# A change to a kernel

A Trainium2 kernel in raw Bass. Each change is traced through the code before it is run; then its result is given, and at the end why.

## The inputs

From the reference program:

~~~python
D_MODEL = 1024
BATCH = 1
SEQ = 256
DEPTH = 1
DEC_BATCH = 8
DEC_SEQ = 4
PAST_LEN = 256
PAGE_SIZE = 128
HEAD_DIM = 64
N_MIXERS = 4
MIX_W = D_MODEL
GROUP_W = MIX_W // N_MIXERS
H_A = GROUP_W // HEAD_DIM
H_B = GROUP_W // HEAD_DIM
H_C = GROUP_W // HEAD_DIM
H_D = GROUP_W // HEAD_DIM
LORA_W = 64
LORA_A = 64
LORA_G = 128
A_PROJ = 3 * GROUP_W + LORA_W + LORA_A + LORA_G
B_PROJ = 3 * GROUP_W + H_B
C_PROJ = 2 * GROUP_W
D_PROJ = 3 * GROUP_W
IN_W = A_PROJ + B_PROJ + C_PROJ + D_PROJ
IN_SPLITS = (A_PROJ, A_PROJ + B_PROJ, A_PROJ + B_PROJ + C_PROJ)
CHUNK = 128
Q_BLOCK = 128
DIL_PATTERNS = ((128, 1), (512, 4), (2048, 16))
DIL_MAX_WINDOW = 2048
N_MEM = 256
CA_HEADS = 4
CA_HEAD_DIM = D_MODEL // CA_HEADS
CA_W = CA_HEADS * CA_HEAD_DIM
PEER_HEADS = 8
PEER_DK = 256
N_KEYS = 128
N_EXPERTS = N_KEYS * N_KEYS
PEER_TOPK = 16
PEER_BLOCK = 128
FORGET_BIAS = 3.0
NORM_EPS = 1e-6
GN_EPS = 64e-5
NEG_INF = -1e30
kernel_name = "hybrid_rwkv7_fox_sgu_dilated_peer_step"
~~~

The reference program's inputs, by name, type and shape:

~~~text
x_prompt: float32 [1, 256, 1024]
x_sample: float32 [8, 4, 1024]
mem_prompt: float32 [1, 256, 1024]
state_a_wkv: float32 [1, 8, 4, 64, 64]
state_a_shift: float32 [1, 8, 1024]
cache_b_k: float32 [1, 20, 128, 4, 64]
cache_b_v: float32 [1, 20, 128, 4, 64]
cache_b_logf: float32 [1, 20, 128, 4]
cache_d_k: float32 [1, 8, 256, 4, 64]
cache_d_v: float32 [1, 8, 256, 4, 64]
cache_mem_k: float32 [1, 8, 256, 4, 256]
cache_mem_v: float32 [1, 8, 256, 4, 256]
page_table: int32 [8, 2]
norm_g: float32 [1, 3, 1024]
w_in: float32 [1, 1024, 3076]
b_f: float32 [1, 4]
a_mu: float32 [1, 1024]
a_w0: float32 [1, 256]
a_w2: float32 [1, 64, 256]
a_a0: float32 [1, 256]
a_a2: float32 [1, 64, 256]
a_g2: float32 [1, 128, 256]
a_kk: float32 [1, 256]
a_ka: float32 [1, 256]
a_rk: float32 [1, 4, 64]
a_lnw: float32 [1, 256]
a_lnb: float32 [1, 256]
c_lng: float32 [1, 256]
c_lnb: float32 [1, 256]
c_ws: float32 [1, 4, 128, 128]
c_bs: float32 [1, 4, 128]
out_g: float32 [1, 1024]
w_out: float32 [1, 1024, 1024]
ca_mem_g: float32 [1, 1024]
ca_wq: float32 [1, 1024, 1024]
ca_wk: float32 [1, 1024, 1024]
ca_wv: float32 [1, 1024, 1024]
ca_wo: float32 [1, 1024, 1024]
peer_wq: float32 [1, 1024, 2048]
peer_keys: float32 [1, 8, 2, 128, 128]
peer_u: float32 [1, 16384, 1024]
peer_v: float32 [1, 16384, 1024]
final_g: float32 [1024]
~~~

## The kernel

This version passes the check below. Parts that the changes do not touch are left out, as marked.

~~~python
from contextlib import ExitStack
import concourse.bass as bass
import numpy as np
from concourse import mybir
ALU = mybir.AluOpType
ACT = mybir.ActivationFunctionType
F32 = mybir.dt.float32
I32 = mybir.dt.int32
U32 = mybir.dt.uint32
X = mybir.AxisListType.X
P = 128
D = 1024
KC = D // P
T = 256
B, Q = 8, 4
TS = B * Q
N = T + TS
TILES = [(0, P), (P, P), (T, TS)]
# ... lines 19 to 23 left out
CH = 32
HEADS, TOPK, NK = 8, 16, 128
# ... lines 26 to 28 left out
BLOCKS = (
    [("w_in", 256 * i, 256, "F") for i in range(6)]
    + [("w_in", 1536, 260, "T"), ("w_in", 1796, 256, "F"), ("w_in", 2052, 256, "T"),
       ("w_in", 2308, 256, "F"), ("w_in", 2564, 256, "F"), ("w_in", 2820, 256, "T")]
    + [("ca_wk", 256 * i, 256, "F") for i in range(4)]
    + [("ca_wv", 256 * i, 256, "T") for i in range(4)]
    + [("w_out", 256 * i, 256, "T") for i in range(4)]
    + [("ca_wq", 256 * i, 256, "F") for i in range(4)]
    + [("ca_wo", 256 * i, 256, "T") for i in range(4)]
    + [("peer_wq", 256 * i, 256, "F") for i in range(8)]
# ... lines 39 to 44 stand in the diff
BQ, BK, CU, DQ, DK = 8, 10, 12, 14, 16
TBV, TLF, TCV, TDV, TW = 0, 256, 260, 516, 772
def linear_units():
    units, last = [], []
    for b, (name, c0, n, form) in enumerate(BLOCKS):
# ... lines 50 to 55 left out
UNITS, LAST = linear_units()
# ... lines 57 to 61 left out
def constants():
# ... lines 63 to 98 left out
        mult = sum(((off >= 0) & (off <= w) & (off % d == 0)) * 1.0 for w, d in DIL)
# ... lines 100 to 107 left out
    cols["iota16"] = np.tile(np.arange(16.0), (P, 1))
# ... lines 109 to 111 left out
    where, at = {}, 0
# ... lines 113 to 116 left out
CONST, CONST_AT = constants()
# ... lines 118 to 124 left out
class Steps:
# ... lines 126 to 128 left out
    def sem(self, name):
        if name not in self.sems:
            self.sems[name] = self.new(name)
            self.order.setdefault(name, [])
        return self.sems[name]
    def inc(self, name, step=None):
        s = self.sem(name)
        self.order[name].append(step)
        return s, 1
    def at(self, name, step):
        s = self.sem(name)
        order = self.known.get(name)
        return s, 1 if order is None else order.index(step) + 1
    def now(self, name):
        return self.sem(name), len(self.order[name])
# ... lines 144 to 151 stand in the diff
    put("const", CONST.shape[1])
    put("cols", NCOLS)
    put("xT", KC, N)
    put("W", RING, KC, WCOLS)
    put("YT", KC, N)
# ... lines 157 to 164 left out
    at[0] = base
    put("hT", 18, N)
    put("hTok", 3, TW)
    at[0] = max(at[0], norms_end)
# ... lines 169 to 200 left out
    end, at[0] = at[0], mix
# ... lines 202 to 218 left out
    mix2, at[0] = at[0], mix
    put("SQ", KC, N)
    put("RS", 4, N)
    at[0] = mix2
    assert at[0] <= nc.sbuf_usable_end, at[0]
    at[0] = max(at[0], end)
    at[0] = base
    put("X1", 3, D)
    put("XN", 3, D)
    put("gr", 3, D)
    peer = at[0]
    put("hX", KC, N)
    put("QX", B, KC, 32)
    put("MK", KC, MEM)
    put("MV", 2, D)
    put("MR", 4, KC * MEM)
    put("SCx", 2, 256)
    put("PTx", 2, 2, P)
    put("SSx", 256)
    put("PTy", 2, P)
    put("softx", 64)
# ... lines 240 to 251 stand in the diff
    put("cur2", 2, NK)
    put("cand", TOPK, TOPK)
    put("cand2", TOPK, TOPK)
    put("eq", 2, TOPK, TOPK)
    put("ts", 2, TOPK)
    put("ti", 2, TOPK, dt=U32)
    put("tif", 2, TOPK)
    put("bj", 2, TOPK, dt=U32)
# ... lines 260 to 270 stand in the diff
    with ctx:
        S = Steps(lambda n: ctx.enter_context(nc.semaphore(n)), steps_known)
        M = sbuf_map(nc)
        PS = ctx.enter_context(nc.psum_tensor("ps", [P, 8, 512], F32))
        block = ctx.enter_context(nc.Block())
        program(nc, io, S, M, PS, block)
    return S.order
def program(nc, io, S, M, PS, block):
    inc, at, now = S.inc, S.at, S.now
    def cst(name, rows=P, cols=None):
        a, n = CONST_AT[name]
        return M["const"][0:rows, a:a + (cols or n)]
    def col(name, chunk, p0=0, p1=P):
# ... lines 284 to 288 left out
    xT, W, YT, stat, stage = M["xT"], M["W"], M["YT"], M["stat"], M["stage"]
# ... lines 290 to 296 left out
    rT, kT, vT = hT[:, 0:2, :], hT[:, 2:4, :], hT[:, 4:6, :]
    ORDER = (
        [("lin", b) for b in range(12)] + [("rw_pre", 0), ("lin", 12), ("rw_kk", 0), ("lin", 13), ("lin", 14),
         ("rw_vec", 0), ("rw_tile", 0), ("rw_tile", 1), ("rw_scan", 0), ("rw_tile", 2), ("rw_sample", 0), ("rw_out", 0)]
        + [("lf", 0), ("lin", 15), ("lin", 16), ("lin", 17), ("attn", 0), ("sgu", 0), ("lin", 18), ("lin", 19),
# ... lines 302 to 311 stand in the diff
    def peer_tiles():
        return ((0, 0, 8), (1, 8, 8), (2, 16, 2))
    AUNITS = [(BQ, BK, TBV, 2, h, qb) for h in range(4) for qb in range(2)] \
        + [(DQ, DK, TDV, 6, h, qb) for h in range(4) for qb in range(2)]
    NA = len(AUNITS)
    SC, PT, LFU, lf, soft = (M[k] for k in ("SC", "PT", "LFU", "lf", "soft"))
# ... lines 318 to 321 left out
        for par in range(2):
# ... lines 323 to 343 left out
    def _(sp):
        sp.dma_start(M["x"][:, 0, :], io["x_all"][0:P, :]).then_inc(S.sem("x0_in"), 16)
        sp.dma_start(M["cols"][:], io["cols"]).then_inc(S.sem("cols_in"), 16)
        sp.dma_start(M["const"][:], io["const"]).then_inc(S.sem("const_in"), 16)
        sp.dma_start(M["x"][:, 1, :], io["x_all"][P:T, :]).then_inc(S.sem("x1_in"), 16)
        sp.dma_start(M["x"][0:TS, 2, :], io["x_all"][T:N, :]).then_inc(S.sem("x2_in"), 16)
        for t in range(2):
            sp.dma_start(M["xm"][:, t, :], io["mem_prompt"][t * P:(t + 1) * P, :]).then_inc(S.sem(f"xm{t}_in"), 16)
        def load_block(b):
            name, c0, n, _ = BLOCKS[b]
            if b >= RING:
                sp.wait_ge(S.sem("pe_lin"), LAST[b - RING])
            sp.dma_start(W[:, b % RING, :, 0:n], io[name].rearrange("(k p) n -> p k n", p=P)[:, :, c0:c0 + n])\
                .then_inc(S.sem(f"w{b % RING}_in"), 16)
# ... lines 358 to 364 left out
        for a, n, name in ((0, GW, "c_lng"), (GW, GW, "c_lnb"), (2 * GW, 4, "b_f")):
            sp.dma_start(M["rows"][:, a:a + n], io[name].to_broadcast([P, n])).then_inc(S.sem("rows_in"), 16)
        for b in range(3, 20):
            load_block(b)
        sp.wait_ge(*at("act_lin", ("unit", LAST[11])))
        n_out = 0
        for name, src in (("o_bk", hT[:, BK:BK + 2, :]), ("o_dk", hT[:, DK:DK + 2, :]),
                          ("o_tok0", hTok[:, 0, :]), ("o_tok1", hTok[:, 1, :]), ("o_tok2", hTok[0:TS, 2, :])):
            sp.dma_start(io[name], src).then_inc(S.sem("out_sp"), 16)
# ... lines 374 to 380 left out
        sp.wait_ge(*at("dve_y", "a"))
# ... lines 382 to 389 left out
        sp.wait_ge(*at("dve_sg", ("v", 2)))
# ... lines 391 to 396 left out
        for t, (t0, m) in enumerate(TILES):
            sp.dma_start(X1[0:m, t, :], io["x_all"][t0:t0 + m, :]).then_inc(S.sem("X1_in"), 16)
        for r in range(3):
            sp.dma_start(gr[:, r, :], io["gains"][r:r + 1, :].to_broadcast([P, D])).then_inc(S.sem("gr_in"), 16)
        sp.dma_start(MK[:], io["o_memk"].rearrange("(c p) m -> p c m", p=P)).then_inc(S.sem("mk_in"), 16)
        sp.dma_start(MV[:], io["o_memv"].rearrange("(k p) n -> p k n", p=P)).then_inc(S.sem("mv_in"), 16)
        for b in range(23, 28):
            load_block(b)
        for i in range(2 * B):
            if i >= 4:
# ... lines 407 to 416 stand in the diff
        for t, (t0, m) in enumerate(TILES):
            sp.wait_ge(*at("dve_fin", ("y", t)))
            sp.dma_start(io["o_y"][t0:t0 + m, :], X1[0:m, t, :]).then_inc(S.sem("out_sp"), 16)
        sp.wait_ge(S.sem("out_sp"), 16 * (n_out + 8))
    @block.tensor
    def _(pe):
        mm, tr = nc.tensor.matmul, nc.tensor.transpose
        npose = [0]
        def transposes(kind, t, src, m, done):
            for half in range(2):
# ... lines 427 to 431 left out
                ins.then_inc(*inc(done, npose[0]))
# ... lines 433 to 437 left out
        def linear(b, src="xT"):
            name, c0, n, form = BLOCKS[b]
            pe.wait_ge(S.sem(f"w{b % RING}_in"), 16 * (b // RING + 1))
            w = W[:, b % RING, :, :]
            for u in range(LAST[b - 1] if b else 0, LAST[b]):
                _, cc, nn, t = UNITS[u]
                if u >= 2:
                    dve, count = EVAC[u - 2]
                    pe.wait_ge(S.sem("dve_lin" if dve else "act_lin"), count)
                a = M[src]
                for k in range(KC):
# ... lines 449 to 451 left out
                    else:
                        t0, m = TILES[t]
                        ins = mm(PS[0:m, u % 2, 0:nn], a[:, k, t0:t0 + m], w[:, k, 0:nn],
                                 start=k == 0, stop=k == KC - 1)
                ins.then_inc(*inc("pe_lin", ("unit", u + 1)))
# ... lines 457 to 482 left out
        def rw_tile(t):
            t0, m = TILES[t]
# ... lines 485 to 562 left out
            for i, par, c, h, ph in heads():
                mm(PS[ph, 4, c * m:(c + 1) * m], TOK[0:m, 3, hs(h)], a4t(i), start=True, stop=False,
                   skip_group_check=True)
                ins = mm(PS[ph, 4, c * m:(c + 1) * m], U0n[0:m, hs(h)], a3t(i), start=False, stop=True,
                         skip_group_check=True)
# ... lines 568 to 570 left out
            for cc in range(4):
                bank = (2, 3, 6, 7)[cc]
                rows = slice(CH * cc, CH * cc + CH)
# ... lines 574 to 591 left out
        def rw_sample():
            hs = lambda h: slice(h * HD, (h + 1) * HD)
            pe.wait_ge(*at("dve_rw", ("T", 2)))
            for c in range(2):
                pe.wait_ge(*at("pool_rw", ("x", c)))
                for par in range(2):
                    h, ph, fs = 2 * c + par, slice(HD * par, HD * par + HD), slice(HD * par, HD * par + HD)
                    mm(PS[ph, 2 + c, :], WA[0:TS, 0, hs(h)], XB[:, :, fs], start=True, stop=True,
                       skip_group_check=True)
                    mm(PS[ph, 6 + c, :], TOK[0:TS, 2, hs(h)], XV[:, :, fs], start=True, stop=False,
                       skip_group_check=True)
                    ins = mm(PS[ph, 6 + c, :], TOK[0:TS, 1, hs(h)], XU[:, :, fs], start=False, stop=True,
                             skip_group_check=True)
# ... lines 605 to 631 left out
        def attn():
            for s in range(NA + 2):
                if s < NA:
                    u = s
                    qc, kc, _, _, h, qb = AUNITS[u]
# ... lines 637 to 644 left out
                    if fox:
                        pe.wait_ge(*at("dve_at", ("lfu", u)))
                        ins = mm(ps[:, 0:P], LFU[:, u % 2, 0, :], lstr, start=False, stop=qb == 0,
                                 skip_group_check=True)
                        if qb:
                            ins = mm(ps[:, 0:w], LFU[:, u % 2, 1, :], ones_lstr, start=False, stop=True,
                                     skip_group_check=True)
# ... lines 652 to 659 left out
                if s >= 2:
                    u = s - 2
                    _, _, vc, _, h, qb = AUNITS[u]
# ... lines 663 to 670 left out
        def sgu():
            for t, (t0, m) in enumerate(TILES):
# ... lines 673 to 677 left out
                for i, par, c, h, ph in heads():
                    ins = mm(PS[ph, 2 + t % 2, c * m:(c + 1) * m], VL[0:m, t, h * HD:(h + 1) * HD],
                             M["wm"][:, h, :] if t < 2 else M["wm4"][:, h, :], start=True, stop=True,
                             skip_group_check=True)
                ins.then_inc(*inc("pe_sg", t))
        def sattn():
            for g, (kc, vc) in enumerate(((BK, TBV), (DK, TDV))):
                ps = PS[:, 2 + g, :]
                if g == 0:
# ... lines 687 to 692 left out
                    mm(ps[:, 0:PAST + TS], M["LFN"][:], cst("lf_new_r", TS), start=False, stop=False,
                       skip_group_check=True)
                else:
                    pe.wait_ge(S.sem("dk_in"), 16)
                for b in range(B):
                    rows = slice(32 * (b // 2), 32 * (b // 2) + 32)
# ... lines 699 to 731 left out
        def norm(i):
            for t, (t0, m) in enumerate(TILES):
                pe.wait_ge(*at("dve_nx", (i, t)))
                for half in range(2):
                    bank = 2 + 2 * t + half
                    for j in range(4):
                        k = 4 * half + j
# ... lines 739 to 744 stand in the diff
                if s < nu:
                    h, qb = CUNITS[s]
                    if s == 0:
                        pe.wait_ge(*at("act_lin", ("unit", LAST[27])))
                        pe.wait_ge(S.sem("mk_in"), 16)
                    else:
                        if s >= 2:
                            pe.wait_ge(*at("act_cx", ("p", s - 2)))
# ... lines 753 to 756 left out
                if 1 <= s <= nu:
                    u = s - 1
                    pe.wait_ge(*at("dve_cx", ("p", u)))
                    if u >= 2:
                        pe.wait_ge(*at("act_cx", ("pt", u - 2)))
# ... lines 762 to 764 left out
                if s >= 2:
                    u = s - 2
                    h, qb = CUNITS[u]
                    pe.wait_ge(*at("act_cx", ("pt", u)))
# ... lines 769 to 778 left out
        def scross(_):
            pe.wait_ge(*at("pool_cx", "q"))
            for b in range(B):
                rows = slice(32 * (b // 2), 32 * (b // 2) + 32)
                pe.wait_ge(S.sem(f"mr{b % 4}_in"), 16 * (b // 4 + 1))
# ... lines 784 to 791 left out
            pe.wait_ge(*at("act_cx", "pts"))
            pe.wait_ge(*at("dve_cx", ("o", len(CUNITS) - 1)))
            for b in range(B):
                pe.wait_ge(S.sem(f"mr{b % 4}_in"), 16 * ((b + B) // 4 + 1))
                for c in range(KC):
                    a = b * 16 + c // 2 * Q
                    for kt in range(2):
                        ins = mm(PS[:, 6, (c * B + b) * Q:(c * B + b + 1) * Q],
# ... lines 800 to 829 stand in the diff
                    pe.wait_ge(S.sem("act_dg"), it * TOPK + k + 1)
                    for half in range(2):
                        ins = mm(PS[:, 2 + 2 * t + half, :], dg[:, k % 4, :], VR[:, k % NR, half * 512:(half + 1) * 512],
                                 start=False, stop=False, skip_group_check=True)
                    ins.then_inc(S.sem("v_free"), 1)
            for t, it0, n in peer_tiles():
                if t < 2:
                    with pe.Fori(0, n // 2) as i:
                        for j in range(2):
                            rounds(t, i * 2 + (it0 + j), j)
                else:
                    for j in range(n):
                        rounds(t, it0 + j, j)
            pe.wait_ge(*at("dve_fin", "copy"))
            for half in range(2):
# ... lines 845 to 851 stand in the diff
                if arg == 12:
                    pe.wait_ge(*at("dve_xT", 9))
                if arg == 20:
                    pe.wait_ge(*at("dve_gn", 3))
                elif arg == 28:
                    pe.wait_ge(*at("act_cx", "ys"))
# ... lines 858 to 884 left out
    def _(act):
        A = nc.scalar.activation
        act.wait_ge(S.sem("const_in"), 16)
        for i, (kind, t) in enumerate(NORMS0):
            m = rows_of(kind, t)
            act.wait_ge(S.sem(f"{kind}{t}_in"), 16)
# ... lines 891 to 899 left out
        def evacuate(b):
# ... lines 901 to 903 left out
            for u in range(LAST[b - 1] if b else 0, LAST[b]):
                _, cc, nn, t = UNITS[u]
                c0 = BLOCKS[b][1] + cc
                act.wait_ge(*at("pe_lin", ("unit", u + 1)))
                src, scale = PS[:, u % 2, 0:N], 1.0
                if name == "w_in" and t is None:
                    j = c0 // P if c0 < 1536 else (c0 - 1796) // P + CU if c0 < 2052 else (c0 - 2308) // P + DQ
                    dst = hT[:, j, :]
                    scale = HD ** -0.5 if j in (BQ, BQ + 1, DQ, DQ + 1) else 1.0
# ... lines 913 to 919 stand in the diff
                    dst, src = hTok[0:m, t, off:off + nn], PS[0:m, u % 2, 0:nn]
                else:
                    k = u - LAST[11]
                    dst, src = stage[:, k % 2, :], PS[:, u % 2, 0:256]
                    if k >= 2:
                        act.wait_ge(S.sem(f"out_stage{k % 2}"), 16 * (k // 2))
                ins = A(dst, src, ACT.Copy, scale=scale)
                ins.then_inc(*inc("act_lin", ("unit", u + 1)))
                if 12 <= b < 20:
                    act.wait_ge(*at("act_lin", ("unit", u + 1)))
                    out = io["o_memk"][c0:c0 + P, :] if t is None else io["o_memv"][t * P:(t + 1) * P, c0:c0 + 256]
                    act.dma_start(out, stage[:, k % 2, :]).then_inc(S.sem(f"out_stage{k % 2}"), 16)
        def rw_pre():
# ... lines 933 to 941 left out
            A(gg[:], PS[:, 6:8, 0:N], ACT.Copy).then_inc(*inc("act_rw", "g"))
# ... lines 943 to 949 left out
        def rw_tile(t):
# ... lines 951 to 977 left out
            t0 = TILES[t][0]
# ... lines 979 to 985 left out
        def log_forget():
            act.wait_ge(*at("dve_lf", "x"))
            for step, src, dst, kw in (("abs", 0, 12, {}), ("exp", 12, 12, {"scale": -1.0}), ("ln", 12, 12, {"bias": 1.0})):
                f = {"abs": ACT.Abs, "exp": ACT.Exp, "ln": ACT.Ln}[step]
                A(soft[:, dst:dst + 12], soft[:, src:src + 12], f, **kw).then_inc(*inc("act_lf", step))
                act.wait_ge(*now("act_lf"))
        def attn():
            for s in range(NA + 1):
                if s < NA:
                    w = P * (AUNITS[s][5] + 1)
                    act.wait_ge(*at("dve_at", ("sc", s)))
                    A(SC[:, s % 2, 0:w], SC[:, s % 2, 0:w], ACT.Exp, bias=soft[:, 24 + s % 2:25 + s % 2],
                      accum_out=soft[:, 26 + s % 2:27 + s % 2]).then_inc(*inc("act_at", ("p", s)))
# ... lines 999 to 1006 left out
        def sgu():
            act.wait_ge(*at("dve_y", "a"))
# ... lines 1009 to 1012 left out
            for t, (t0, m) in enumerate(TILES):
                act.wait_ge(*at("dve_sg", ("var", t)))
                A(soft[0:m, 44 + t:45 + t], soft[0:m, 38 + t:39 + t], ACT.Sqrt, scale=1.0 / GW,
                  bias=cst("eps", m, 1)).then_inc(*inc("act_sg", ("rms", t)))
        def sattn():
            for g in range(2):
                act.wait_ge(*at("dve_sa", ("sc", g)))
                A(SS[:, g, :], SS[:, g, :], ACT.Exp, bias=soft[:, 48 + g:49 + g], accum_out=soft[:, 50 + g:51 + g])\
                    .then_inc(*inc("act_sa", ("p", g)))
            for g in range(2):
                act.wait_ge(*at("pe_sa", ("pt", g)))
                A(PTs[:, g, 0:2, :].rearrange("p a b -> p (a b)"), PS[:, 4 + g, 0:2 * P], ACT.Copy)
                A(PTs[0:TS, g, 2, :], PS[0:TS, 4 + g, 2 * P:3 * P], ACT.Copy).then_inc(*inc("act_sa", ("pt", g)))
# ... lines 1026 to 1032 stand in the diff
                A(M["RS"][:, g, :], PS[:, 2 + g, 0:N], ACT.Sqrt, scale=1.0 / GW, bias=cst("eps")[:, 0:1])\
                    .then_inc(*inc("act_gn", ("rms", g)))
        def norm(i):
            for t, (t0, m) in enumerate(TILES):
                act.wait_ge(S.sem("dve_lin"), 12 * i + 10 + t)
                A(XN[0:m, t, :], X1[0:m, t, :], ACT.Square, accum_out=softx[0:m, t:t + 1]).then_inc(*inc("act_nq", (i, t)))
            for t, (t0, m) in enumerate(TILES):
# ... lines 1040 to 1042 left out
            for t, (t0, m) in enumerate(TILES):
                for half in range(2):
                    act.wait_ge(*at("pe_nx", (i, t, half)))
                    A(xT[:, 4 * half:4 * half + 4, t0:t0 + m],
                      PS[:, 2 + 2 * t + half, :].rearrange("p (k m) -> p k m", k=4)[:, :, 0:m], ACT.Copy)\
                        .then_inc(*inc("act_nx", (i, t, half)))
        def cross(_):
            nu = len(CUNITS)
            for s in range(nu + 1):
                if s < nu:
# ... lines 1053 to 1055 left out
                    A(SCx[:, s % 2, :], PS[:, 2 + s % 2, 0:MEM], ACT.Exp, bias=softx[:, 8 + s % 2:9 + s % 2],
                      accum_out=softx[:, 10 + s % 2:11 + s % 2]).then_inc(*inc("act_cx", ("p", s)))
                if s >= 1:
# ... lines 1059 to 1062 left out
                    A(PTx[:, u % 2, :, :].rearrange("p a b -> p (a b)"), PS[:, 4 + u % 2, 0:2 * P], ACT.Copy)\
                        .then_inc(*inc("act_cx", ("pt", u)))
        def scross(_):
            act.wait_ge(*at("dve_cx", "mxs"))
            A(SSx[:], PS[:, 2, 0:MEM], ACT.Exp, bias=softx[:, 16:17], accum_out=softx[:, 17:18])\
                .then_inc(*inc("act_cx", "p_s"))
            act.wait_ge(*at("pe_cx", "pts"))
            A(PTy[:].rearrange("p a b -> p (a b)"), PS[:, 4, 0:2 * P], ACT.Copy).then_inc(*inc("act_cx", "pts"))
# ... lines 1071 to 1081 stand in the diff
                  accum_out=M["gs"][:, 2 + par:3 + par]).then_inc(S.sem("act_g"), 1)
                act.wait_ge(S.sem("u_free"), it * TOPK + NR + TOPK)
                A(M["gl"][:, par, :], M["act"][:, par, :], ACT.Gelu).then_inc(S.sem("act_gl"), 1)
                act.wait_ge(S.sem("dve_w"), it + 1)
                for k in range(TOPK):
                    act.wait_ge(S.sem("v_free"), it * TOPK + (k + NR - 3))
                    A(dg[:, k % 4, :], ident, ACT.Copy, scale=M["wv"][:, par, k:k + 1]).then_inc(S.sem("act_dg"), 1)
            def finish(t):
                src = PS[:, 2 + 2 * t:4 + 2 * t, :] if t < 2 else PS[0:TS, 0:2, :]
                m = TILES[t][1]
                if t < 2:
                    act.wait_ge(S.sem("v_free"), NR + P * (t + 1))
                else:
                    act.wait_ge(*at("pe_fin", "sum"))
                A(XN[0:m, t, :].rearrange("p (a b) -> p a b", a=2), src, ACT.Square,
                  accum_out=M["gs"][0:m, 4 + t:5 + t]).then_inc(*inc("act_fin", ("sq", t)))
                act.wait_ge(*now("act_fin"))
                A(M["gs"][0:m, 8 + t:9 + t], M["gs"][0:m, 4 + t:5 + t], ACT.Sqrt, scale=1.0 / D, bias=cst("eps", m, 1))\
                    .then_inc(*inc("act_fin", ("rms", t)))
            for t, it0, n in peer_tiles():
                if t < 2:
                    with act.Fori(0, n // 2) as i:
                        for j in range(2):
# ... lines 1105 to 1114 stand in the diff
            elif stage_name in EXTRA:
                EXTRA[stage_name](arg)
            elif stage_name == "lf":
                log_forget()
            elif stage_name == "attn":
# ... lines 1120 to 1138 left out
    def _(dve):
        V = nc.vector
        for i, (kind, t) in enumerate(NORMS0):
            m = rows_of(kind, t)
            dve.wait_ge(*at("act_rms", i))
            V.reciprocal(stat[0:m, 16 + i:17 + i], stat[0:m, 8 + i:9 + i]).then_inc(*inc("dve_rstd", i))
        dve.wait_ge(S.sem("cols_in"), 16)
        def feature_major(n, src_xn, kind, t, dst, gain, done):
            m = rows_of(kind, t)
            t0 = TILES[t][0]
            for half in range(2):
                dve.wait_ge(*at("pe_xT", n + half))
                V.tensor_tensor(dst[:, 4 * half:4 * half + 4, t0:t0 + m],
                                xpose_bank(n + half).rearrange("p (k m) -> p k m", k=4)[:, :, 0:m],
                                colb(gain, 4 * half, 4 * half + 4, m), ALU.mult).then_inc(*inc(done, n + half))
# ... lines 1154 to 1165 left out
        def link(ins, sem="dve_seq", step=None):
            ins.then_inc(*inc(sem, step))
            dve.wait_ge(*now(sem))
        TT = V.tensor_tensor
        STT = V.scalar_tensor_tensor
# ... lines 1171 to 1219 left out
        def rw_tile(t):
            t0, m = TILES[t]
# ... lines 1222 to 1239 left out
            for par in range(2):
                src = PS[0:m, 6 + par, 0:2 * m].rearrange("p (c s) -> p c s", c=2)
# ... lines 1242 to 1266 left out
            for cc in range(4):
# ... lines 1268 to 1273 left out
                last = t0 + cc * CH + CH - 1
# ... lines 1275 to 1277 left out
        def rw_scan():
            for n in range(8):
                dve.wait_ge(*at("pe_rw", ("st", n)))
                for c in range(2):
                    last = n * CH + CH - 1
# ... lines 1283 to 1334 left out
        def attn():
            for s in range(NA + 2):
                if s < NA:
                    qc, _, _, _, h, qb = AUNITS[s]
# ... lines 1339 to 1364 left out
                if s >= 2:
                    u = s - 2
                    _, _, _, yc, h, qb = AUNITS[u]
# ... lines 1368 to 1402 left out
        def sattn():
            dve.wait_ge(S.sem("pt_in"), 16)
            link(V.tensor_scalar(M["idx"][:], M["pt"][:], float(PAGE), cst("prow"), ALU.mult, ALU.add), "dve_sa", "idx")
# ... lines 1406 to 1424 left out
            for g, yc in enumerate((2, 6)):
                dve.wait_ge(*at("pe_sa", ("o", g)))
                for par in range(2):
                    ph = slice(HD * par, HD * par + HD)
                    for c in range(2):
                        ins = V.tensor_copy(YT[ph, yc + c, T:N].rearrange("p (b q) -> p b q", q=Q),
# ... lines 1431 to 1438 stand in the diff
                link(V.reciprocal(M["RS"][:, g, :], M["RS"][:, g, :]))
                for j in range(2):
                    k = 2 * g + j
                    ins = STT(YT[:, k, :], YT[:, k, :], col("gout", k), M["RS"][:, g, :], ALU.mult, ALU.mult)
                ins.then_inc(*inc("dve_gn", g))
        def linear_add(b):
# ... lines 1445 to 1448 left out
            for u in range(LAST[b - 1], LAST[b]):
                _, cc, nn, t = UNITS[u]
                m, c0 = TILES[t][1], BLOCKS[b][1]
                dve.wait_ge(*at("pe_lin", ("unit", u + 1)))
                x = X1[0:m, t, c0:c0 + nn]
                TT(x, x, PS[0:m, u % 2, 0:nn], ALU.add).then_inc(S.sem("dve_lin"), 1)
        def norm(i):
# ... lines 1456 to 1462 left out
        def cross(_):
            nu = len(CUNITS)
            for s in range(nu + 2):
# ... lines 1466 to 1469 left out
                if 1 <= s <= nu:
                    u = s - 1
                    dve.wait_ge(*at("act_cx", ("p", u)))
# ... lines 1473 to 1482 left out
        def scross(_):
            dve.wait_ge(*at("pe_mr", ("k", B - 1)))
            V.tensor_reduce(softx[:, 16:17], PS[:, 2, 0:MEM], X, ALU.max, negate=True).then_inc(*inc("dve_cx", "mxs"))
            dve.wait_ge(*at("act_cx", "p_s"))
# ... lines 1487 to 1499 stand in the diff
                for c in range(2):
                    ins = V.max(ts[:, c, 0:8], cur[:, c, :])
                then(ins)
                for c in range(2):
                    V.max_index(ti[:, c, 0:8], ts[:, c, 0:8], cur[:, c, :])
                    ins = V.match_replace(cur2[:, c, :], ts[:, c, 0:8], cur[:, c, :], -3e38)
                then(ins)
                for c in range(2):
                    ins = V.max(ts[:, c, 8:16], cur2[:, c, :])
                then(ins)
                for c in range(2):
                    V.max_index(ti[:, c, 8:16], ts[:, c, 8:16], cur2[:, c, :])
                then(TT(cand[:], ts[:, 0, :].unsqueeze(2).to_broadcast([P, TOPK, TOPK]),
                        ts[:, 1, :].unsqueeze(1).to_broadcast([P, TOPK, TOPK]), ALU.add))
                V.tensor_copy(tif[:], ti[:])
                flat, flat2 = (a[:].rearrange("p a b -> p (a b)") for a in (cand, cand2))
                then(V.max(bs[:, par, 0:8], flat))
                V.max_index(bj[:, 0, 0:8], bs[:, par, 0:8], flat)
                then(V.match_replace(flat2, bs[:, par, 0:8], flat, -3e38))
                then(V.max(bs[:, par, 8:16], flat2))
                then(V.max_index(bj[:, 0, 8:16], bs[:, par, 8:16], flat2))
                V.tensor_scalar(bji[:, 0, :], bj[:, 0, :], 4, None, ALU.logical_shift_right)
                then(V.tensor_scalar(bji[:, 1, :], bj[:, 0, :], 15, None, ALU.bitwise_and))
                then(V.tensor_copy(bjf[:], bji[:]))
                for c in range(2):
                    ins = TT(eq[:, c, :, :], bjf[:, c, :].unsqueeze(2).to_broadcast([P, TOPK, TOPK]),
                             cst("iota16").unsqueeze(1).to_broadcast([P, TOPK, TOPK]), ALU.is_equal)
                then(ins)
                for c in range(2):
# ... lines 1529 to 1540 stand in the diff
                    ins.then_inc(S.sem("dve_loop"), 1)
# ... lines 1542 to 1563 stand in the diff
                        for j in range(2):
# ... lines 1565 to 1582 stand in the diff
                EXTRA[stage_name](arg)
            elif stage_name == "lf":
                log_forget()
            elif stage_name == "attn":
                attn()
            elif stage_name == "sgu":
# ... lines 1589 to 1608 left out
    def _(pool):
        G = nc.gpsimd
        pool.wait_ge(*at("dve_xn", ("xm", 1)))
        pool.wait_ge(*at("act_lin", ("unit", 1)))
        G.memset(MT[:], 0.0)
        G.memset(ST[:, 0, :, :], 0.0).then_inc(*inc("pool_rw", "zero"))
# ... lines 1615 to 1623 left out
        pool.wait_ge(*at("dve_y", "a"))
        G.memset(QB[:], 0.0).then_inc(*inc("pool_sa", "z"))
        pool.wait_ge(*now("pool_sa"))
# ... lines 1627 to 1634 left out
        pool.wait_ge(*now("pool_sa"))
        pool.wait_ge(*at("dve_sa", "idx"))
        for name, dst, pool_rows, width in (("glf_in", M["lfg"][:], "lf_pool", 4), ("gath_in", KTB[:], "k_pool", 256),
                                            ("gv_in", VB[:], "v_pool", 256)):
# ... lines 1639 to 1645 left out
        G.memset(QX[:], 0.0).then_inc(*inc("pool_cx", "z"))
        pool.wait_ge(*now("pool_cx"))
        pool.wait_ge(*at("act_lin", ("unit", LAST[27])))
        for c in range(KC):
            for par in range(2):
# ... lines 1651 to 1676 stand in the diff
    import concourse.bacc as bacc
    from concourse.bass_utils import run_bass_kernel_spmd
    f = {k: np.asarray(v) for k, v in inputs.items()}
    ins, outs = {}, {}
    ins["x_all"] = np.concatenate([f["x_prompt"].reshape(T, D), f["x_sample"].reshape(TS, D)])
# ... lines 1682 to 1688 left out
        ins[k] = f[k][0]
# ... lines 1690 to 1723 left out
        io = {}
# ... lines 1725 to 1730 left out
    for _ in range(2):
# ... lines 1732 to 1750 left out
~~~

## The check

Each version is built for the chip and then run in the instruction-level simulator with its race detector on. The run must end, and the outputs must be finite and agree with the reference within bounds. A version can fail by a data race, a semaphore race, a deadlock, NaN or inf, wrong values, a read of memory that it has not written, or a refusal by the build. The simulator fills memory that was never written with NaN and refuses most reads of bytes that still belong to an earlier tile.

## Change 1, to the kernel above

~~~diff
--- before.py
+++ after.py
@@ -39,6 +39,7 @@
 )
 RING = 3
 NR = 8
+AHEAD = 4
 NIT = 18
 LINKS = 15
 WCOLS = 260
@@ -144,8 +145,10 @@
 def sbuf_map(nc):
     m = {}
     at = [(nc.sbuf_base + 63) // 64 * 64]
+    places = {}
     def put(name, *shape, dt=F32, rows=P):
         size = int(np.prod(shape)) * 4
+        places[name] = at[0]
         m[name] = nc.alloc_sbuf_tensor_at(name, [rows, *shape], dt, offset=at[0])
         at[0] += (size + 63) // 64 * 64
         return m[name]
@@ -240,12 +243,8 @@
     assert at[0] <= nc.sbuf_usable_end, at[0]
     at[0] = peer
     put("UR", NR, D)
-    v0 = at[0]
     put("VR", NR, D)
-    vend, at[0] = at[0], v0
-    put("qP", 16, N)
     put("keys", 16, NK)
-    at[0] = max(at[0], vend)
     put("SA", NIT, 2, NK)
     put("dg", 4, P)
     put("cur", 2, NK)
@@ -260,11 +259,17 @@
     put("bji", 2, TOPK, dt=U32)
     put("bjf", 2, TOPK)
     put("ef", 2, TOPK)
-    put("idxp", 2, TOPK, dt=U32)
+    put("idxu", 2, TOPK, dt=U32)
+    put("idxv", 2, TOPK, dt=U32)
     for name in ("bs", "ge", "act", "gl", "wv"):
         put(name, 2, TOPK)
     put("gs", 16)
     assert at[0] <= nc.sbuf_usable_end, at[0]
+    at[0] = places["YT"]
+    put("qPa", KC, N)
+    at[0] = places["const"] + 4 * CONST_AT["m_ab"][0]
+    put("qPb", KC, N)
+    assert at[0] <= places["const"] + 4 * CONST_AT["iota16"][0]
     return m
 def build(nc, io, steps_known=None):
     ctx = ExitStack()
@@ -302,10 +307,13 @@
            ("sattn", 0), ("gnorm", 0)]
         + [("lin", b) for b in range(20, 24)] + [("norm", 0)] + [("lin", b) for b in range(24, 28)]
         + [("cross", 0), ("scross", 0)] + [("lin", b) for b in range(28, 32)] + [("norm", 1)]
-        + [("lin", b) for b in range(32, 40)] + [("peer", 0)])
+        + [("lin", 32), ("score", 0), ("lin", 33)]
+        + [s for h in range(1, 7) for s in (("lin", 33 + h), ("score", h))] + [("score", 7), ("peer", 0)])
     X1, XN, gr, hX, QX, MK, MV, MR, SCx, PTx, SSx, PTy, softx = (
         M[k] for k in ("X1", "XN", "gr", "hX", "QX", "MK", "MV", "MR", "SCx", "PTx", "SSx", "PTy", "softx"))
-    UR, VR, qP, keys, SA, dg = (M[k] for k in ("UR", "VR", "qP", "keys", "SA", "dg"))
+    UR, VR, keys, SA, dg = (M[k] for k in ("UR", "VR", "keys", "SA", "dg"))
+    def qP(chunk):
+        return M["qPa" if chunk < KC else "qPb"][:, chunk % KC, :]
     CUNITS = [(h, qb) for h in range(4) for qb in range(2)]
     def x_of_block(b):
         return "xT" if b < 12 or 24 <= b < 28 or b >= 32 else "xmT" if b < 20 else "YT"
@@ -407,10 +415,12 @@
                 j = i - 4
                 sp.wait_ge(*at("pe_mr", ("k", j) if j < B else ("v", j - B)))
             sp.dma_start(MR[:, i % 4, :], io["mk_s" if i < B else "mv_s"][i % B]).then_inc(S.sem(f"mr{i % 4}_in"), 16)
-        for b in range(28, 40):
+        for b in range(28, 31):
             load_block(b)
         sp.wait_ge(*at("act_cx", "ys"))
         sp.dma_start(keys[:], io["keysT"]).then_inc(S.sem("keys_in"), 16)
+        for b in range(31, 40):
+            load_block(b)
         sp.wait_ge(*at("dve_nx", (1, 2)))
         for g in range(4):
             sp.dma_start(gr[32 * g:32 * g + 32, 0, :], XN[0:TS, 2, :]).then_inc(S.sem("xs_in"), 16)
@@ -739,6 +749,8 @@
                         ins = tr(PS[:, bank, j * P:j * P + m], XN[0:m, t, k * P:(k + 1) * P], ident[0:m, 0:m])
                     ins.then_inc(*inc("pe_nx", (i, t, half)))
             pe.wait_ge(*at("act_nx", (i, 2, 1)))
+            if i == 1:
+                residual([0, 1]).then_inc(S.sem("v_free"), NR)
         def cross(_):
             nu = len(CUNITS)
             for s in range(nu + 2):
@@ -800,30 +812,30 @@
                                  MR[:, b % 4, kt * D + c * P:kt * D + (c + 1) * P], PTy[:, kt, a:a + Q],
                                  start=kt == 0, stop=kt == 1)
                 ins.then_inc(*inc("pe_mr", ("v", b)))
-        def peer(_):
-            pe.wait_ge(*at("act_lin", ("unit", LAST[39])))
-            pe.wait_ge(S.sem("keys_in"), 16)
-            for it in range(NIT):
-                if it >= 2:
-                    pe.wait_ge(*at("act_s", it - 2))
-                for c in range(2):
-                    if it < 16:
-                        t, h = it // 8, it % 8
-                        ins = mm(PS[:, it % 2, c * NK:(c + 1) * NK], qP[:, 2 * h + c, t * P:(t + 1) * P],
-                                 keys[:, 2 * h + c, :], start=True, stop=True)
-                    else:
-                        for g in range(4):
-                            h = 2 * g + it - 16
-                            ins = mm(PS[32 * g:32 * g + 32, it % 2, c * NK:(c + 1) * NK], qP[:, 2 * h + c, T:N],
-                                     keys[:, 2 * h + c, :], start=True, stop=True, skip_group_check=True)
-                ins.then_inc(*inc("pe_s", it))
-            pe.wait_ge(*at("act_nx", (1, 2, 1)))
-            for t in range(3):
+        def residual(tiles):
+            for t in tiles:
                 m = TILES[t][1]
                 for half in range(2):
                     ins = mm(PS[:, 2 + 2 * t + half, :], ident[0:m, :], X1[0:m, t, half * 512:(half + 1) * 512],
                              start=True, stop=False, skip_group_check=True)
-            ins.then_inc(S.sem("v_free"), NR)
+            return ins
+        def score(h):
+            if h == 0:
+                pe.wait_ge(S.sem("keys_in"), 16)
+            else:
+                pe.wait_ge(S.sem("act_s"), h)
+            pe.wait_ge(*at("act_lin", ("unit", LAST[32 + h])))
+            for c in range(2):
+                for t in range(2):
+                    mm(PS[:, 6, (2 * t + c) * NK:(2 * t + c + 1) * NK], qP(2 * h + c)[:, t * P:(t + 1) * P],
+                       keys[:, 2 * h + c, :], start=True, stop=True)
+                rows = slice(32 * (h // 2), 32 * (h // 2) + 32)
+                ins = mm(PS[rows, 7, c * NK:(c + 1) * NK], qP(2 * h + c)[:, T:N], keys[:, 2 * h + c, :],
+                         start=True, stop=True, skip_group_check=True)
+            ins.then_inc(S.sem("pe_s"), 1)
+        def peer(_):
+            pe.wait_ge(S.sem("act_s"), NIT)
+            residual([2])
             def rounds(t, it, j):
                 for k in range(TOPK):
                     pe.wait_ge(S.sem(f"v{k % NR}_in"), (it * (TOPK // NR) + k // NR + 1) * 16)
@@ -845,7 +857,7 @@
                 ins = mm(PS[0:TS, half, :], cst("groupsum"), M["VR"][:, 0, half * 512:(half + 1) * 512],
                          start=True, stop=True)
             ins.then_inc(*inc("pe_fin", "sum"))
-        EXTRA = {"norm": norm, "cross": cross, "scross": scross, "peer": peer}
+        EXTRA = {"norm": norm, "cross": cross, "scross": scross, "score": score, "peer": peer}
         pe.wait_ge(*at("dve_xT", 5))
         for stage_name, arg in ORDER:
             if stage_name == "lin":
@@ -913,7 +925,7 @@
                 elif name == "ca_wq":
                     dst, scale = hX[:, c0 // P, :], 256 ** -0.5
                 elif name == "peer_wq":
-                    dst = qP[:, c0 // P, :]
+                    dst = qP(c0 // P)
                 elif name == "w_in":
                     m = TILES[t][1]
                     off = {1536: TBV, 2052: TCV, 2820: TDV}[c0]
@@ -1026,7 +1038,7 @@
         def gnorm():
             act.wait_ge(*at("dve_y", "d"))
             for g, done in enumerate(("a", "b", "c", "d")):
-                act.wait_ge(*at("dve_y", done))
+                act.wait_ge(*(at("dve_sg", ("y", 2)) if done == "c" else at("dve_y", done)))
                 A(M["SQ"][:, 2 * g:2 * g + 2, :], YT[:, 2 * g:2 * g + 2, :], ACT.Square).then_inc(*inc("act_gn", ("sq", g)))
             for g in range(4):
                 act.wait_ge(*at("pe_gn", g))
@@ -1071,11 +1083,13 @@
             act.wait_ge(*at("pe_mr", ("v", B - 1)))
             A(YT[:, :, T:N], PS[:, 6, 0:KC * TS].rearrange("p (c m) -> p c m", c=KC), ACT.Copy)\
                 .then_inc(*inc("act_cx", "ys"))
+        def score(h):
+            act.wait_ge(S.sem("pe_s"), h + 1)
+            rows = slice(32 * (h // 2), 32 * (h // 2) + 32)
+            A(SA[rows, 16 + h % 2, :, :].rearrange("p a b -> p (a b)"), PS[rows, 7, 0:2 * NK], ACT.Copy)
+            A(SA[:, h:h + 9:8, :, :].rearrange("p t a b -> p t (a b)"), PS[:, 6, :].rearrange("p (t n) -> p t n", t=2),
+              ACT.Copy).then_inc(S.sem("act_s"), 1 if h < 7 else NIT - 7)
         def peer(_):
-            for it in range(NIT):
-                act.wait_ge(*at("pe_s", it))
-                A(SA[:, it, :, :].rearrange("p a b -> p (a b)"), PS[:, it % 2, 0:2 * NK], ACT.Copy)\
-                    .then_inc(*inc("act_s", it))
             def weights(it, par):
                 act.wait_ge(S.sem("topk_done"), it + 1)
                 A(M["ge"][:, par, :], M["bs"][:, par, :], ACT.Exp, bias=M["gs"][:, par:par + 1],
@@ -1105,10 +1119,10 @@
                             weights(i * 2 + (it0 + j), j)
                 else:
                     for j in range(n):
+                        finish(j)
                         weights(it0 + j, j)
-            for t in range(3):
-                finish(t)
-        EXTRA = {"norm": norm, "cross": cross, "scross": scross, "peer": peer}
+            finish(2)
+        EXTRA = {"norm": norm, "cross": cross, "scross": scross, "score": score, "peer": peer}
         for stage_name, arg in ORDER:
             if stage_name == "lin":
                 evacuate(arg)
@@ -1431,8 +1445,6 @@
                                             PS[ph, 6 + g, c * 64:(c + 1) * 64].rearrange("p (b x) -> p b x", b=B)
                                             [:, :, Q * par:Q * par + Q])
                 link(ins, "dve_y", "bd"[g])
-                if g == 0:
-                    V.memset(soft[:, 60:61], 0.0).then_inc(*inc("dve_y", "c"))
         def gnorm():
             for g in range(4):
                 dve.wait_ge(*at("act_gn", ("rms", g)))
@@ -1487,13 +1499,13 @@
             link(V.reciprocal(softx[:, 18:19], softx[:, 17:18]))
             V.tensor_scalar(SSx[:], SSx[:], softx[:, 18:19], None, ALU.mult).then_inc(*inc("dve_cx", "ps"))
         def peer(_):
-            cur, cur2, cand, cand2, eq, ts, ti, tif, bj, bji, bjf, ef, idxp, bs, gs = (
+            cur, cur2, cand, cand2, eq, ts, ti, tif, bj, bji, bjf, ef, idxu, idxv, bs, gs = (
                 M[k] for k in ("cur", "cur2", "cand", "cand2", "eq", "ts", "ti", "tif", "bj", "bji", "bjf", "ef",
-                               "idxp", "bs", "gs"))
+                               "idxu", "idxv", "bs", "gs"))
             linked = dve.alloc_register("linked")
-            dve.wait_ge(*at("act_lin", ("unit", LAST[39])))
+            dve.wait_ge(*at("act_cx", "ys"))
             V.memset(gs[:], 0.0).then_inc(S.sem("u_free"), NR)
-            def topk(n, par, then, used=None):
+            def topk(n, par, then):
                 dve.wait_ge(S.sem("act_s"), n + 1)
                 then(V.tensor_copy(cur[:].rearrange("p a b -> p (a b)"),
                                    SA[:].rearrange("p n a b -> p (n a b)")[:, bass.ds(n * 2 * NK, 2 * NK)]))
@@ -1529,12 +1541,10 @@
                     ins = TT(eq[:, c, :, :], eq[:, c, :, :], tif[:, c, :].unsqueeze(1).to_broadcast([P, TOPK, TOPK]), ALU.mult)
                 then(ins)
                 then(V.tensor_reduce(ef[:], eq[:], X, ALU.add))
-                if used is not None:
-                    dve.wait_ge(S.sem("v_free"), used)
                 V.tensor_scalar(gs[:, par:par + 1], bs[:, par, 0:1], -1.0, None, ALU.mult)
-                STT(idxp[:, par, :], ef[:, 0, :], float(NK), ef[:, 1, :], ALU.mult, ALU.add)\
+                STT(idxu[:, par, :], ef[:, 0, :], float(NK), ef[:, 1, :], ALU.mult, ALU.add)\
                     .then_inc(S.sem("topk_done"), 1)
-            def body(it, par, x, more=True):
+            def body(it, par, x, last=False):
                 local = [0]
                 def then(ins):
                     local[0] += 1
@@ -1542,22 +1552,35 @@
                     dve.reg_mov(linked, it * LINKS + local[0])
                     dve.wait_ge(S.sem("keys_in"), 16)
                     dve.wait_ge(S.sem("dve_loop"), linked)
+                if last:
+                    then = link
                 for k in range(TOPK):
                     dve.wait_ge(S.sem(f"u{k % NR}_in"), (it * (TOPK // NR) + k // NR + 1) * 16)
                     V.tensor_tensor_reduce(out=UR[:, k % NR, :], in0=UR[:, k % NR, :], in1=x, scale=1.0, scalar=0.0,
                                            op0=ALU.mult, op1=ALU.add, accum_out=M["act"][:, par, k:k + 1])\
                         .then_inc(S.sem("u_free"), 1)
-                if more:
-                    topk(it + 1, 1 - par, then, it * TOPK + NR)
+                dve.wait_ge(S.sem("v_free"), it * TOPK + 1)
+                V.tensor_copy(idxv[:, par, :], idxu[:, par, :])
                 dve.wait_ge(S.sem("act_gl"), it + 1)
                 V.reciprocal(gs[:, 12 + par:13 + par], gs[:, 2 + par:3 + par])
                 then(TT(M["wv"][:, par, :], M["ge"][:, par, :], M["gl"][:, par, :], ALU.mult))
-                if more:
-                    assert local[0] == LINKS, local[0]
                 V.tensor_scalar(M["wv"][:, par, :], M["wv"][:, par, :], gs[:, 12 + par:13 + par], None, ALU.mult)\
                     .then_inc(S.sem("dve_w"), 1)
+                if not last:
+                    topk(it + 2, par, then)
+                    assert local[0] == LINKS, local[0]
+            def finish(t):
+                m = TILES[t][1]
+                dve.wait_ge(*at("act_fin", ("rms", t)))
+                src = PS[:, 2 + 2 * t:4 + 2 * t, :] if t < 2 else PS[0:TS, 0:2, :]
+                link(V.reciprocal(gs[0:m, 14:15], gs[0:m, 8 + t:9 + t]))
+                ins = STT(X1[0:m, t, :].rearrange("p (a b) -> p a b", a=2), src, gs[0:m, 14:15],
+                          gr[0:m, 2, :].rearrange("p (a b) -> p a b", a=2), ALU.mult, ALU.mult)
+                ins.then_inc(*inc("dve_fin", ("y", t)))
+                dve.wait_ge(*now("dve_fin"))
             dve.wait_ge(*now("dve_seq"))
-            topk(0, 0, link)
+            for n in range(2):
+                topk(n, n, link)
             for t, it0, n in peer_tiles():
                 if t < 2:
                     with dve.Fori(0, n // 2) as i:
@@ -1565,18 +1588,13 @@
                             body(i * 2 + (it0 + j), j, XN[:, t, :])
                 else:
                     dve.wait_ge(S.sem("xs_in"), 16 * 4)
+                    finish(0)
                     for j in range(n):
-                        body(it0 + j, j, gr[:, 0, :], more=j == 0)
+                        body(it0 + j, j, gr[:, 0, :], last=True)
+                    finish(1)
             dve.wait_ge(S.sem("v_free"), NR + NIT * TOPK)
             V.tensor_copy(VR[:, 0, :].rearrange("p (a b) -> p a b", a=2), PS[:, 6:8, :]).then_inc(*inc("dve_fin", "copy"))
-            for t, (t0, m) in enumerate(TILES):
-                dve.wait_ge(*at("act_fin", ("rms", t)))
-                src = PS[:, 2 + 2 * t:4 + 2 * t, :] if t < 2 else PS[0:TS, 0:2, :]
-                link(V.reciprocal(gs[0:m, 14:15], gs[0:m, 8 + t:9 + t]))
-                ins = STT(X1[0:m, t, :].rearrange("p (a b) -> p a b", a=2), src, gs[0:m, 14:15],
-                          gr[0:m, 2, :].rearrange("p (a b) -> p a b", a=2), ALU.mult, ALU.mult)
-                ins.then_inc(*inc("dve_fin", ("y", t)))
-                dve.wait_ge(*now("dve_fin"))
+            finish(2)
         EXTRA = {"norm": norm, "cross": cross, "scross": scross, "peer": peer, "lin": linear_add}
         for stage_name, arg in ORDER:
             if stage_name in EXTRA:
@@ -1651,26 +1669,36 @@
                 a = par * 16 + c // 2 * Q
                 ins = G.tensor_copy(QX[:, par::2, c, a:a + Q], hX[:, c, T:N].rearrange("p (b q) -> p b q", q=Q)[:, par::2, :])
         ins.then_inc(*inc("pool_cx", "q"))
-        pool.wait_ge(*at("act_s", NIT - 1))
+        pool.wait_ge(*at("act_cx", "ys"))
         free_slots = pool.alloc_register("free_slots")
-        def gathers(it, par):
-            pool.wait_ge(S.sem("topk_done"), it + 1)
-            for name, ring, free in (("u", UR, "u_free"), ("v", VR, "v_free")):
-                for k in range(TOPK):
-                    pool.reg_mov(free_slots, it * TOPK + (k + 1))
-                    pool.wait_ge(S.sem("keys_in"), 16)
-                    pool.wait_ge(S.sem(free), free_slots)
-                    G.indirect_dma_start(ring[:, k % NR, :], None, io[f"peer_{name}"],
-                                         bass.IndirectOffsetOnAxis(ap=M["idxp"][:, par, k:k + 1], axis=0))\
-                        .then_inc(S.sem(f"{name}{k % NR}_in"), 16)
-        for t, it0, n in peer_tiles():
-            if t < 2:
-                with pool.Fori(0, n // 2) as i:
-                    for j in range(2):
-                        gathers(i * 2 + (it0 + j), j)
-            else:
-                for j in range(n):
-                    gathers(it0 + j, j)
+        def gather(name, it, k, par):
+            ring, idx = (UR, M["idxu"]) if name == "u" else (VR, M["idxv"])
+            pool.reg_mov(free_slots, it * TOPK + (k + 1))
+            pool.wait_ge(S.sem("keys_in"), 16)
+            pool.wait_ge(S.sem(f"{name}_free"), free_slots)
+            G.indirect_dma_start(ring[:, k % NR, :], None, io[f"peer_{name}"],
+                                 bass.IndirectOffsetOnAxis(ap=idx[:, par, k:k + 1], axis=0))\
+                .then_inc(S.sem(f"{name}{k % NR}_in"), 16)
+        def gathers(it, par, left=2):
+            for k in range(TOPK):
+                if k + AHEAD == TOPK and left == 2:
+                    pool.wait_ge(S.sem("topk_done"), it + 3)
+                if k + AHEAD < TOPK and left >= 1:
+                    gather("u", it + 1, k + AHEAD, 1 - par)
+                elif k + AHEAD >= TOPK and left == 2:
+                    gather("u", it + 2, k + AHEAD - TOPK, par)
+                if k == 0:
+                    pool.wait_ge(S.sem("dve_w"), it + 1)
+                gather("v", it, k, par)
+        for n in range(TOPK + AHEAD):
+            if n % TOPK == 0:
+                pool.wait_ge(S.sem("topk_done"), n // TOPK + 1)
+            gather("u", n // TOPK, n % TOPK, n // TOPK)
+        with pool.Fori(0, (NIT - 2) // 2) as i:
+            for j in range(2):
+                gathers(i * 2 + j, j)
+        for j in range(2):
+            gathers(NIT - 2 + j, j, left=1 - j)
 def feature_columns(a):
     return np.ascontiguousarray(np.asarray(a, np.float32).reshape(-1, P).T)
 def kernel(**inputs):
~~~

### Trace

1. Hunks in order.
 - Adds `AHEAD = 4`; `put` records byte places.
 - `sbuf_map`: `keys` leaves the shadow of `VR` and goes after it; `qP` becomes `qPa` (over `YT`) and `qPb` (over `const` from `m_ab`, ending before `iota16`); `idxp` splits into `idxu`, `idxv`.
 - ORDER: `("score", h)` interleaved with blocks 32 to 39.
 - SP: keys load placed after blocks 28 to 30 and `act_cx "ys"`, before block 31.
 - PE: `residual([0, 1])` in norm 1 (banks 2 to 5, `v_free`); `score(h)` in banks 6 and 7 (`pe_s`); `residual([2])` in `peer`.
 - ACT: `qP(...)` destination; gnorm waits `("y", 2)` on `dve_sg`; `score` evacuates to `SA` (`act_s`); `finish` moved.
 - DVE: memset for `"c"` removed; `topk` two iterations ahead; `idxv` copy; `finish` moved.
 - Pool: gathers interleaved, u 20 rows ahead of v.

2. Layout of the peer overlay, in bytes from `peer`. The first occupant is the cross group: `hX` 8·288·4 = 9216; `QX` 8·8·32·4 = 8192, to 17408; `MK` 8192 (256 memory columns), to 25600; `MV` 8192, to 33792; `MR` 4·2048·4 = 32768, to 66560; `SCx` 2048, to 68608; `PTx` 2048, to 70656; `SSx` 1024, to 71680; `PTy` 1024, to 72704; `softx` 256, to 72960. All are multiples of 64. Then `at[0] = peer` restarts: `UR` 0 to 32768, `VR` 32768 to 65536, `keys` 8192 bytes at 65536 to 73728, `SA` from 73728.
 Before the change `keys` began at 32768 + 16·288·4 = 51200 and ended at 59392, inside `MR` only. Now it covers the last 1024 bytes of `MR` and all of `SCx`, `PTx`, `SSx`, `PTy` and `softx`.

3. Question: are those tenants dead when `sp.dma_start(keys[:], io["keysT"])` is issued? Its gate is `sp.wait_ge(*at("act_cx", "ys"))`. That instruction runs after `pe_mr ("v", B-1)`, so the last reads of `MR` and `PTy` are past; `SCx`, `PTx` and `SSx` are consumed earlier in the same chain. These five close by that wait.

4. `softx` is different. ORDER places `("lin", 28..31)` and then `("norm", 1)` after `scross`. ACT's `norm(i)` runs for i = 1: `A(XN[0:m, t, :], X1[0:m, t, :], ACT.Square, accum_out=softx[0:m, t:t+1])`. It writes `softx` columns 0, 1 and 2, at 72704 to 72716. In `keys` terms that is float (72704 − 65536)/4 = 1792, which is chunk 14, keys 0 to 2: head 7, c = 0.

5. Does anything put the keys DMA before or after those writes? The ACT wait is `act.wait_ge(S.sem("dve_lin"), 12 * i + 10 + t)`, so 22 to 24, raised by `linear_add` of blocks 28 to 31. Those depend on `pe_lin`, and through it on `w{b % RING}_in` for the weight blocks. Block 31 is issued by SP after the keys DMA, but the Trainium skill's DMA page says that completion is not FIFO per issuing engine, and only the full semaphore count shows that data has landed. `keys_in` is waited on in `score(0)` on PE, after norm 1, and later by the Pool and DVE loops. No printed wait on `keys_in` precedes the ACT Square. Part of `linear_add` and of `norm` on DVE is not printed, and nothing is assumed about it.
 So the keys DMA writes these bytes and ACT's accumulator output writes them too, with no wait on `keys_in` between the two.

6. Even with an order, the bytes would still be in conflict. If the DMA lands first, keys chunk 14 keeps sums of squares in place of three key columns; if it lands last, norm 1's statistics may be keys. Either way values are damaged, but the unordered pair comes first in time.

7. `qPa` over `YT`: last reader is lin 31 on PE, which reads `YT`. ACT writes `qPa` in block 32 after `pe_lin` of block 32, and matmuls complete in program order. Closed by `act.wait_ge(*at("pe_lin", ("unit", u + 1)))`. For `qPb`, the masks' users in the printed code belong to earlier stages; the assert bounds its end at `iota16`. Where `groupsum` and `eps` sit in `const` is not printed.

8. PSUM: `residual([0, 1])` fills banks 2 to 5 after `act_nx (1, 2, 1)`, the last ACT read in norm 1. `score` uses 6 and 7, with linear blocks alternating 0 and 1. Score h waits `act_s >= h`, so bank 6 has been copied out before reuse. `residual([2])` overwrites 6 and 7 after `act_s >= NIT`; increments are 7·1 + 11 = 18 = NIT. Sample rows for h = 0..7 cover four quadrants in `SA[.., 16 + h % 2]`. This holds.

9. LINKS: `then` in `topk` fires 14 times (copy, max, replace, max, add, max, replace, max, index, and, copy, equal, mult, reduce), and the `wv` product makes 15, as asserted. Only iterations 0 to 15 use the register count; 16 and 17 take `link`.

10. Gather pipeline. First trip: Pool issues u rows 0 to 19 after `topk_done` 1 and 2; row 19 needs `u_free` 20, so 12 rows consumed beyond the initial NR = 8. DVE's body 0 consumes them without any v. It then waits `v_free >= 1`, met by NR, copies `idxv`, raises `dve_w` to 1, and Pool starts v. Middle, it = 7: at k = 12 Pool waits `topk_done` 10, raised at the end of body 7, which needs `v_free >= 113`, so 105 rounds: v rows of iteration 6 through k = 8, already gathered by then. Last: `left=0` issues v only, and `dve_w` 18 comes from body 17. No cycle appears. The `idxv` parity is safe: at body it, all rounds of it − 2 have completed.

11. `finish(0)` on ACT waits `v_free` 136 and precedes `weights(16)`; DVE's `finish(0)` precedes body 16 and needs only that. `finish(1)` on ACT waits 264, reached by rounds of iteration 15. Closed.

12. Space: `keys` adds 8192 bytes and `idxv` little; the base cannot be formed from printed lines, so a build refusal stays only a residual possibility.

13. Weighing: the `keys`/`softx` overlap is present in every schedule, and no printed wait on `keys_in` orders the DMA with ACT's accumulator writes in norm 1. The forecast is a data race in SBUF, met before the wrong scores of head 7 could be compared.

Verdict before the run: it fails with a data race (chance of passing: 5 in 100).

### Result

The version read memory that it had not written, or went out of bounds.

~~~text
RuntimeError: Attempt to read data for sbuf tensor keys_136 (id: 93) accessed memory that's potentially conflicting with
  - softx_133 (line 152, 
~~~

## Trying a fix

Steps 4 and 5 found it: `keys_136` is read over bytes of `softx_133`, the overlap at 72704; the message is cut before further owners. The repair must keep `keys` off `softx`. Swapping it with `SA` does so at equal total; delaying the load would put it behind norm 1.

~~~diff
--- before.py
+++ after.py
@@ -245,6 +245,6 @@
     put("UR", NR, D)
     put("VR", NR, D)
+    put("SA", NIT, 2, NK)
     put("keys", 16, NK)
-    put("SA", NIT, 2, NK)
     put("dg", 4, P)
     put("cur", 2, NK)
~~~

`SA` returns to 65536, and `keys` spans 83968 to 92160, past the cross group's end at 72960. `softx` then lies under `SA` row 7, first written by `score(7)`, after norm 1. The total is unchanged, since both sizes are multiples of 64. Risks are an older tenant under the new `keys` place, or a fault hidden so far in the `qPb` overlay on `const`; neither shows in printed lines, so passing is likelier. Chance of passing: 77 in 100.

The patched version deadlocked.

~~~text
DeadlockException: Deadlock detected!
simulate(): machine quiescent with 8 timeline(s) still parked — deadlock:
  Core 0: DVE waits for ACT, ACT waits for PE, PE waits for PL, PL waits for DVE.
  The program has branches, so an instruction said to be still to come may never run.
  Core 0: DVE is stuck at I-5663 (Reciprocal, kernel.py:1576): act_fin (Sem189) is 0 and must be >= 2. ACT I-4010 (Activation, kernel.py:1110) would add 1, but comes 17 instructions after I-3978, where ACT is stuck; 5 more instructions would add to it.
  Core 0: ACT is stuck at I-3978 (Activation, kernel.py:1102): v_free (Sem165) is 252 and must be >= 253. PE I-2812 (Matmult, kernel.py:844) adds 1 on each pass of its loop, and PE is stuck in that loop at I-2943; 63 more instructions would add to it.
[cut]
~~~

### A second try, on top of the first

The first fault is gone: no read conflict on `keys` is reported, and a cycle it hid now shows; the message is cut. `v_free` 252 means 8 + 244, so PE stands at round 4 of iteration 15. Pool puts `gather("u", 16, 8, 0)` in front of `gather("v", 15, 4, 1)`; that u row needs `u_free` 265, hence 257 rows consumed, the first of body 16. DVE stands before body 16 in `finish(0)`, waiting `act_fin` 2. ACT reaches its `finish(0)` only after `weights(15)`, whose k = 8 needs `v_free` 253, round 4. Step 11 was wrong to call this closed. DVE's `finish(0)` before body 16 set it off. The repair must let body 16 consume rows first; `finish(1)` must likewise stay behind body 17. Moving only DVE's call keeps the gather order.

~~~diff
--- before.py
+++ after.py
@@ -1589,8 +1589,7 @@
                 else:
                     dve.wait_ge(S.sem("xs_in"), 16 * 4)
-                    finish(0)
                     for j in range(n):
                         body(it0 + j, j, gr[:, 0, :], last=True)
-                    finish(1)
+                        finish(j)
             dve.wait_ge(S.sem("v_free"), NR + NIT * TOPK)
             V.tensor_copy(VR[:, 0, :].rearrange("p (a b) -> p a b", a=2), PS[:, 6:8, :]).then_inc(*inc("dve_fin", "copy"))
~~~

Body 16 now frees rows before any `act_fin` wait, so Pool reaches v row 4 and `weights(15)` ends. ACT's `finish(0)` needs only `v_free` 136, and `act_gl` 17 follows. In iteration 16, u row 8 of 17 needs `u_free` 281, the first row of body 17, which follows `finish(0)`, by then satisfied. `finish(1)` comes after body 17. Recorded counts keep their order. A race or wrong value hidden by the deadlock is the remaining risk, smaller than the case for passing. Chance of passing: 85 in 100.

The patched version passed the check.

The last run passed, which confirms that both moves together are enough in the simulator; it was not run on a chip. No run tested the second move alone. Swapping `keys` and `SA` removes the live overlap at no cost in space, and moving `finish(0)` behind body 16 breaks the cycle. The patch cures both faults. It gives up only tile 0's finish ahead of body 16; the gather pipeline stays.

## Why change 1 failed

The rule that decides the first fault comes from the check as stated: most reads of bytes that still belong to an earlier tile are refused. The refused read is likely the matmul of `score(7)` with c = 0, which reads `keys[:, 14, :]`; the printed part of the message does not name the instruction. In the passing kernel `keys` lay at 51200 to 59392, inside `MR`, clear of the statistics scratch.

The second rule comes from the code. Pool is one in-order stream, so a u gather that waits for a free slot also holds the v gathers behind it. DVE must not put a wait that depends on those v rows in front of the body that frees the slot. Before the change DVE ran each `finish` after all bodies, so such a wait held no u row back.

A chip could be harmed by the first fault: by the code, sums of squares replace keys of head 7.

The trace in hindsight. Steps 2 to 4 found the true overlap, and their byte counts hold. One false turn is step 6, "Either way values are damaged, but the unordered pair comes first in time", repeated in step 13. It assumed that the race detector would speak first. With `keys` landed before the Square, `score(7)` must read bytes last written as `softx`. With `keys` landed between the Square and the reads of its sums, `norm(1)` would read its statistics from bytes written as `keys`, likely refused too. A load that lands after the last read of `softx` in `norm(1)` harms nothing, so "Either way" is too wide as well. A refused read was the stronger forecast.

The printed part of the message reports no race. The patched version no longer has that pair.

The other false turn is in steps 10 and 11. Step 10 followed the gathers without the `finish` calls and wrote "No cycle appears". Step 11 wrote of DVE's `finish(0)` that it "precedes body 16 and needs only that". It also needs ACT to get past `weights(15)`, which stands before ACT's own `finish(0)` and depends on v rows held behind u rows of iteration 16.

To carry over. When a buffer moves within an overlay, recompute in bytes which earlier tenants it now covers and find the last write and read of each, later reuse of small scratch such as `softx` included. Where a live overlap does have an order, weigh the checker's refusal of the read, which follows when the scratch is written after the load lands, above a race report. When one queue gathers ahead for a later iteration, trace each wait moved between bodies through the program order of every engine, not only through the count it names.
